# A change to a kernel

A Trainium2 kernel in raw Bass. Each change is traced through the code before it is run; then its result is given, and at the end why.

## The inputs

From the reference program:

~~~python
D_MODEL = 1024
BATCH = 1
SEQ = 512
DEPTH = 1
MEM_LEN = 256
D_MIX = D_MODEL
DN_HEAD_DIM = 128
DN_HEADS = (D_MIX // 2) // DN_HEAD_DIM
D_DN = DN_HEADS * DN_HEAD_DIM
D_RG = D_MIX - D_DN
RG_BLOCKS = 4
RG_BLOCK_W = D_RG // RG_BLOCKS
RG_C = 8.0
CONV_WIDTH = 4
CHUNK = 64
XA_HEADS = 4
XA_HEAD_DIM = D_MODEL // XA_HEADS
N_EXPERTS = 32
TOP_K = 4
D_FF = D_MODEL
SWIGLU_LIMIT = 7.0
SWIGLU_ALPHA = 1.702
MOE_BLOCK = 128
EPS = 1e-6
kernel_name = "hybrid_deltanet_rglru_memxattn_moe"
~~~

The reference program's inputs, by name, type and shape:

~~~text
x: float32 [1, 512, 1024]
mem: float32 [1, 256, 1024]
norm_mix: float32 [1, 1024]
w_in: float32 [1, 1024, 3080]
dn_conv: float32 [1, 4, 1536]
dn_a_log: float32 [1, 4]
dn_dt_bias: float32 [1, 4]
dn_norm: float32 [1, 128]
rg_conv: float32 [1, 4, 512]
rg_conv_b: float32 [1, 512]
rg_w_a: float32 [1, 4, 128, 128]
rg_b_a: float32 [1, 4, 128]
rg_w_x: float32 [1, 4, 128, 128]
rg_b_x: float32 [1, 4, 128]
rg_lambda: float32 [1, 512]
w_out: float32 [1, 1024, 1024]
norm_cross: float32 [1, 1024]
norm_mem: float32 [1, 1024]
w_cq: float32 [1, 1024, 1024]
w_ckv: float32 [1, 1024, 2048]
w_co: float32 [1, 1024, 1024]
norm_moe: float32 [1, 1024]
w_router: float32 [1, 1024, 32]
b_router: float32 [1, 32]
w_gate: float32 [1, 32, 1024, 1024]
b_gate: float32 [1, 32, 1024]
w_up: float32 [1, 32, 1024, 1024]
b_up: float32 [1, 32, 1024]
w_down: float32 [1, 32, 1024, 1024]
b_down: float32 [1, 32, 1024]
norm_final: float32 [1024]
~~~

## The kernel

This version passes the check below. Parts that the changes do not touch are left out, as marked.

~~~python
import math
from contextlib import ExitStack
import concourse.bass as bass
from concourse import mybir
ALU = mybir.AluOpType
ACT = mybir.ActivationFunctionType
AX_X = mybir.AxisListType.X
F32 = mybir.dt.float32
BF16 = mybir.dt.bfloat16
F32R = mybir.dt.float32r
I32 = mybir.dt.int32
U32 = mybir.dt.uint32
P = 128
EPS = 1e-6
GELU_C = 0.7978845608028654
def build_layer(nc, x, mem, norm_mix, w_in, dn_conv, dn_a_log, dn_dt_bias, dn_norm, rg_conv, rg_conv_b,
# ... lines 17 to 19 left out
    T, D = x.shape[1], x.shape[2]
    NT = T // P
    KT = D // P
    HALF = KT // 2
    H = dn_a_log.shape[1]
    M = mem.shape[1]
    MT = M // P
    XH = 4
    XD = D // XH
# ... lines 29 to 35 left out
    GU = 2 * KT
    SPLIT = GU + KT
# ... lines 38 to 46 left out
    with ExitStack() as ctx:
        def sb(name, shape, dt=F32):
            return ctx.enter_context(nc.sbuf_tensor(name, shape, dt))
        def sem(name):
            return ctx.enter_context(nc.semaphore(name))
        ps = ctx.enter_context(nc.psum_tensor("ps", [P, 8, 512], F32))
        def quarters(bank):
            return ps[:, bank, :].rearrange("p (c f) -> p c f", c=4)
        resid = sb("resid", [P, NT, D])
        with ExitStack() as early:
            early.enter_context(nc.sbuf_tensor("ring_first", [P, 2, KT, D], F32))
            wf = early.enter_context(nc.sbuf_tensor("wf", [P, 2, 2, D], F32R))
            act_lo = early.enter_context(nc.sbuf_tensor("act_lo", [P, KT, T], F32R))
        ring = sb("ring", [P, 3, KT, D])
        ident = sb("ident", [P, P])
# ... lines 62 to 77 left out
        with ExitStack() as front_only:
            xn = front_only.enter_context(nc.sbuf_tensor("xn", [P, 2, D], F32))
# ... lines 80 to 83 left out
            chan = dense.enter_context(nc.sbuf_tensor("chan", [P, 24, T], F32))
        with ExitStack() as attention:
            act_hi = attention.enter_context(nc.sbuf_tensor("act_hi", [P, KT, T], F32R))
            attention.enter_context(nc.sbuf_tensor("chan_first", [P, 8, T], F32))
# ... lines 88 to 134 left out
        nmx = cols(8)
# ... lines 136 to 179 left out
        mem_in, mk_mm, mk_evac = sem("mem_in"), sem("mk_mm"), sem("mk_evac")
        q_evac = sem("q_evac")
        sc_mm, mx_ready, ex_ready, p_ready, pt_mm, pt_evac = (sem(n) for n in ("sc_mm", "mx_ready", "ex_ready", "p_ready", "pt_mm", "pt_evac"))
        o_mm, co_mm, h2_ready = sem("o_mm"), sem("co_mm"), sem("h2_ready")
# ... lines 184 to 193 left out
        wfh_ready, wfl_ready, wf_used, ah_ready, al_ready = (sem(n) for n in ("wfh_ready", "wfl_ready", "wf_used", "ah_ready", "al_ready"))
# ... lines 195 to 210 left out
        F_OUT = 3 * KT
        F_CK = F_OUT + 4 * HALF
        F_CV = F_CK + KT
        F_CQ = F_CV + 2 * HALF
        F_CO = F_CQ + KT
        N_CO = 4 * HALF
# ... lines 217 to 223 stand in the diff
            if f < F_OUT:
                return f // KT
            return W_OUT if f < F_CK else W_CK if f < F_CV else W_CV if f < F_CQ else W_CQ if f < F_CO else W_CO
        def order_of(f):
            return (OUT_ORDER, F_OUT) if f < F_CK else (CV_ORDER, F_CV) if f < F_CQ else (CO_ORDER, F_CO)
        def pair_of(f):
# ... lines 230 to 232 left out
        def by_rows(f):
            return F_OUT <= f < F_CK or F_CV <= f < F_CQ or f >= F_CO
        def piece(f):
# ... lines 236 to 238 left out
            _, n, kp, _ = pair_of(f)
            return w[:, 2 * kp:2 * kp + 2, n * 512:(n + 1) * 512]
        def parts_of(f, part):
            return wf[:, f % 2, part].rearrange("p (k c) -> p k c", k=2 if by_rows(f) else KT)
        def used(f):
# ... lines 244 to 247 left out
            if by_rows(f) and pair_of(f)[3]:
                first = order_of(f)[1]
                done, before = (out_mm, 0) if first == F_OUT else (mk_mm, KT) if first == F_CV else (co_mm, 0)
                return done, before + 2 * len([g for g in range(first, f + 1) if pair_of(g)[3]])
            return wf_used, len([g for g in range(F_OUT, f + 1) if not (F_CK <= g < F_CV or by_rows(g) and pair_of(g)[3])])
# ... lines 253 to 256 left out
        A_MEM = A_DN + MT
        A_H1 = A_MEM + NT
# ... lines 259 to 273 left out
        def _(sp):
# ... lines 275 to 277 left out
            for m in range(NF):
# ... lines 279 to 284 left out
                for h in range(2):
                    s = 2 * SLOT[m] + h
                    sp.dma_start(ring[:, SLOT[m], HALF * h:HALF * (h + 1), :], FRONT[m][h]).then_inc(w_in_slot[s], 16)
# ... lines 288 to 302 left out
            sp.wait_ge(pt_mm, 2 * NT)
            sp.dma_start(gain_row, norm_moe.to_broadcast([P, D])).then_inc(gain_in, 16)
            def rows_out(t):
                sp.wait_ge(xn_ready, 2 * NT + MT + t + 1)
# ... lines 307 to 311 left out
            sp.wait_ge(wfl_ready, F_CO)
# ... lines 313 to 315 left out
            sp.wait_ge(wfl_ready, F_END)
# ... lines 317 to 325 left out
            with sp.Fori(0, n_more) as n:
                e = sp.value_load(experts[0:1, bass.ds(n + 1, 1)], min_val=0, max_val=E - 1)
                for j in range(3):
                    sp.wait_ge(lo_ready, n * SPLIT + (KT * j + KT))
                    sp.dma_start(matrix_at(j), expert_w[j][bass.ds(e, 1)].rearrange("o h p k n -> (o p) h k n"))\
                        .then_inc(w_in_slot[2 * ((GM + j) % 3)], 16)
            sp.wait_ge(lo_ready, n_more * SPLIT + HALF)
# ... lines 333 to 343 left out
        def _(pool):
# ... lines 345 to 360 left out
            for t in (0, 2):
                ts = slice(t * P, (t + 1) * P)
                pool.wait_ge(ah_ready, t + 1)
                pool.tensor_tensor(act_lo[:, :, ts], chan[:, 0:8, ts], act_hi[:, :, ts], ALU.subtract).then_inc(al_ready, 1)
# ... lines 365 to 375 left out
            for j in range(22):
                if j + 2 >= F_POOL:
                    pool.wait_ge(wfl_ready, j + 2)
                    pool.wait_ge(wfh_ready, j + 3)
                    pool.tensor_tensor(parts_of(j + 2, 1), piece(j + 2), parts_of(j + 2, 0), ALU.subtract).then_inc(wfl_ready, 1)
# ... lines 381 to 522 left out
        def _(act):
# ... lines 524 to 551 left out
            def piece_hi(f):
                m = matrix_of(f)
                if f in (0, KT, 2 * KT, F_OUT, F_CK, F_CV, F_CQ, F_CO):
                    act.wait_ge(w_in_slot[2 * SLOT[m]], 16 * FILL[m])
                    act.wait_ge(w_in_slot[2 * SLOT[m] + 1], 16 * FILL[m])
                if f >= 2:
                    act.wait_ge(*used(f - 2))
                act.activation(parts_of(f, 0), piece(f), ACT.Copy).then_inc(wfh_ready, 1)
# ... lines 560 to 596 left out
            def sums_of(j):
                act.wait_ge(l2_done, j + 1)
                act.activation(chan[:, 16 + j], ps[:, 6 + j % 2], ACT.Copy).then_inc(l2_evac, 1)
            for j in range(24):
# ... lines 601 to 616 left out
                if j in (11, 14):
                    i = (11, 14).index(j)
                    act.wait_ge(l2_evac, 4 * i + 4)
                    act.activation(chan[:, 16 + 4 * i:20 + 4 * i], chan[:, 16 + 4 * i:20 + 4 * i], ACT.Sqrt, scale=float(P) if i == 0 else 1.0,
                                   bias=sp_in[:, 0:1] if i == 0 else eps_t).then_inc(norm_ready, 1)
# ... lines 622 to 624 left out
                if j >= 20:
# ... lines 626 to 632 left out
                    act.activation(extra[:, 6 + j % 2], extra[:, 6 + j % 2], ACT.Tanh, scale=GELU_C).then_inc(tanh_ready, 1)
                if 2 <= j < 10:
                    square_of(j - 2)
                if j == 1:
                    act.wait_ge(bias_split, 1)
                    act.activation(b_hi, b_f, ACT.Copy).then_inc(bias_split, 1)
# ... lines 639 to 641 left out
            act.activation(egp, gp, ACT.Exp).then_inc(kdf_ready, 1)
            def q_decay(h):
# ... lines 644 to 646 left out
                act.activation(q_m[:, h % 2], ps[:, h], ACT.Exp).then_inc(decay_ready, 1)
            for h in range(H):
                act.wait_ge(split_ready, h + 1)
                act.activation(a_m[:, h], a_m[:, h], ACT.Exp, scale=-1.0).then_inc(decay_ready, 1)
                act.activation(qkt[:, h], qkt[:, h], ACT.Exp).then_inc(decay_ready, 1)
# ... lines 652 to 654 left out
            act.activation(kdf, kdf, ACT.Exp).then_inc(kdf_ready, 1)
            q_decay(2)
            q_decay(3)
            for n in range(4):
                for g in range(2):
                    act.wait_ge(gate_mm, 2 * n + g + 1)
                    r = (R_BA if g == 0 else R_BX) + n
                    act.activation(act_t[:, 4 * g + n], ps[:, g], ACT.Sigmoid, bias=par[:, r:r + 1]).then_inc(ri_ready, 1)
            def rg_tanh(n):
                act.wait_ge(bx_ready, n + 1)
                act.activation(act_t[:, 4 + n], act_t[:, n], ACT.Tanh, scale=nrate[:, n:n + 1]).then_inc(rt_ready, 1)
            def rg_exp(n):
                act.wait_ge(rt_ready, n + 1)
                act.activation(act_t[:, n], act_t[:, n], ACT.Exp, scale=rate[:, n:n + 1]).then_inc(rt_ready, 1)
            def rg_hi(n):
                act.wait_ge(rg_done, n + 1)
                act.activation(act_hi[:, n], chan[:, 20 + n], ACT.Copy).then_inc(ah_ready, 1)
            for h in range(H):
                act.wait_ge(x1t_done, h + 1)
                act.activation(y_m[:, h], ps[:, X1_BANK[h]], ACT.Copy).then_inc(y1_ready, 1)
            for i in range(24):
# ... lines 676 to 680 left out
                act.activation(q_m[:, i % 2], ps[:, 3 * (i % 2)], ACT.Copy).then_inc(qm_ready, 1)
                if 2 <= i < 22:
                    act.wait_ge(x1t_done, H + i - 1)
                    act.activation(x_m[:, (i - 2) % 4], ps[:, 3 * (i % 2) + 2], ACT.Copy).then_inc(x_lev, 1)
# ... lines 685 to 689 left out
                if i in (4, 7, 10, 13):
                    n = i // 3 - 1
                    act.wait_ge(mult_in, n + 1)
                    act.activation(act_t[:, 4 + n], act_t[:, 4 + n], ACT.Sqrt, scale=2.0).then_inc(mult_ready, 1)
                if i in (16, 19, 22):
                    rg_hi(i // 3 - 5)
            for h in range(H):
                act.wait_ge(wt_done, h + 1)
                act.activation(chan[:, 4 + h], ps[:, 6 + h % 2], ACT.Copy, scale=-1.0).then_inc(wt_ready, 1)
            for c in range(NT):
                for h in range(H):
# ... lines 701 to 703 left out
                    act.activation(vnew[:, h * P:(h + 1) * P], ps[:, h % 2, 0:P], ACT.Copy).then_inc(vn_ready, 1)
# ... lines 705 to 708 left out
            for h in range(H):
# ... lines 710 to 714 left out
                act.activation(onrm(h), ps[:, h % 2], ACT.Sqrt, scale=1.0 / P, bias=eps_t).then_inc(orms_ready, 1)
            for h in range(H):
                for i in ((), (4, 5), (6,), (7,))[h]:
                    piece_hi(F_OUT + i)
                act.wait_ge(dn_done, h + 1)
                act.activation(act_hi[:, (6, 7, 4, 5)[h]], chan[:, 12 + h], ACT.Copy).then_inc(ah_ready, 1)
            s = NT
            memf = chan[:, 0:4, :].rearrange("p a t -> p (a t)").rearrange("p (m d) -> p m d", m=MT)
            for i in range(2 * HALF, 4 * HALF):
                piece_hi(F_OUT + i)
# ... lines 725 to 728 left out
            for m in range(MT):
                ms = slice(m * P, (m + 1) * P)
                act.wait_ge(tr_evac, 2 * (NT + m + 1))
                act.activation(mem_hi[:, :, ms], mem_t[:, :, ms], ACT.Copy).then_inc(ah_ready, 1)
            def norm_h1(t):
                norm_rows(resid[:, t], NT + MT + t, [(h1_ready, (3, 4, 7, 8)[t])])
            def h1_hi(t):
                normed_hi(NT + MT + t, chan[:, 16:24])
            def v_copy(i):
                act.wait_ge(mk_mm, 9 + i)
                act.activation(extra[:, 4 + i // 2 + 2 * (i % 2)], ps[:, i], ACT.Copy).then_inc(mk_evac, 1)
            piece_hi(F_CK)
            piece_hi(F_CK + 1)
            for i in range(KT):
                act.wait_ge(mk_mm, i + 1)
                act.activation(extra[:, 0:4, :].rearrange("p a t -> p (a t)")[:, i * M:(i + 1) * M], ps[:, i % 4, 0:M], ACT.Copy).then_inc(mk_evac, 1)
                piece_hi(F_CK + i + 2)
                if i in (0, 2):
                    norm_h1(i // 2)
            for i in range(KT):
                piece_hi(F_CV + i + 2)
# ... lines 750 to 753 left out
                    norm_h1(i + 1)
                elif i == 3:
                    v_copy(0)
                    v_copy(1)
                elif i == 4:
                    h1_hi(2)
# ... lines 760 to 789 stand in the diff
                link(act.activation(sq_scr, resid[:, t], ACT.Square, accum_out=ss[:, s:s + 1]))
                act.activation(rms[:, s:s + 1], ss[:, s:s + 1], ACT.Sqrt, scale=1.0 / D, bias=eps_t).then_inc(stat_ready, 1)
            def half_h2(t):
                s = 2 * NT + MT + t
                act.wait_ge(h2_ready, 3 + t)
                link(act.activation(sq_scr[:, 0:512], resid[:, t, 0:512], ACT.Square, accum_out=ss[:, s:s + 1]))
                link(act.activation(rms[:, s:s + 1], ss[:, s:s + 1], ACT.Identity, scale=1.0 / D, bias=eps_t))
            def rest_h2(t):
                s = 2 * NT + MT + t
                act.wait_ge(h2_ready, 5 + t)
                link(act.activation(sq_scr[:, 512:D], resid[:, t, 512:D], ACT.Square, accum_out=ss[:, s:s + 1]))
                act.activation(rms[:, s:s + 1], ss[:, s:s + 1], ACT.Sqrt, scale=1.0 / D, bias=rms[:, s:s + 1]).then_inc(stat_ready, 1)
            def scaled_h2(t):
                s = 2 * NT + MT + t
                act.wait_ge(rows_ready, t + 1)
                act.wait_ge(rstd_ready, s + 1)
                act.activation(row_buf[t], row_buf[t], ACT.Copy, scale=rstd[:, s:s + 1]).then_inc(xn_ready, 1)
            def hi(c, block=None):
                m = (GM + c // KT) % 3
                k = c % KT
                if c % KT == 0:
                    slot = 2 * m
                    act.wait_ge(w_in_slot[slot], base[m] + 16 if block is None else block * 16 + (base[m] + 16))
# ... lines 813 to 819 stand in the diff
                    norm_h2(c // 2 - 4)
                if c in (11, 13):
                    scaled_h2((c - 11) // 2)
            half_h2(2)
            half_h2(3)
# ... lines 825 to 830 left out
            act.wait_ge(co_mm, 8)
# ... lines 832 to 834 left out
            act.activation(gates[:], gates[:], ACT.Exp).then_inc(gexp_ready, 1)
# ... lines 836 to 842 left out
            act.activation(x_hi[:, 0:512], xt[:, 0:512], ACT.Copy).then_inc(x0_hi, 1)
            act.wait_ge(xgt_done, 1)
            act.activation(x_hi[:, 512:D], xt[:, 512:D], ACT.Copy).then_inc(xhi_ready, 1)
            act.wait_ge(codes_ready, 1)
            n_more = act.value_load(nblocks[0:1, 1:2], min_val=E - 1, max_val=MAXB - 4)
            def expert_hi(n, last=False):
# ... lines 849 to 851 left out
                act.wait_ge(split_used, n * SPLIT + KT)
                act.activation(gs, ps[:, 0:2, :].rearrange("p b f -> p (b f)"), ACT.Sigmoid, scale=1.702).then_inc(sg_ready, 1)
# ... lines 854 to 856 left out
                for i in range(2):
                    act.wait_ge(hidt_done, n * 2 + (i + 1))
                    act.activation(hid_hi[:, i * 512:(i + 1) * 512], ps[:, 2 + i], ACT.Copy).then_inc(hidhi_ready, 1)
                act.wait_ge(xgt_done, n + 2)
                if not last:
                    act.activation(x_hi[:], xt, ACT.Copy).then_inc(xhi_ready, 1)
                else:
                    act.activation(g_stack, ps[0:3 * E, 6, :], ACT.Copy).then_inc(xhi_ready, 1)
# ... lines 865 to 867 left out
            def scaled_rows(n, dst):
                act.wait_ge(gate_in, n * 16 + 16)
                for i in range(2):
                    act.wait_ge(*((down_done, n + 1) if i == 0 else (split_used, n * SPLIT + SPLIT)))
                    act.activation(dst[:, i * 512:(i + 1) * 512], ps[:, 4 + i], ACT.Copy, scale=gate_sb[:]).then_inc(y_ready, 1)
            with act.Fori(0, n_more) as n:
                expert_hi(n)
                for c in range(NSPLIT):
# ... lines 876 to 880 left out
                    act.activation(split_w(c, 0), ring[:, GM, c], ACT.Copy).then_inc(hi_ready, 1)
            expert_hi(n_more, last=True)
            act.wait_ge(gain_in, 16 * 4)
            act.wait_ge(split_used, n_more * SPLIT + (SPLIT - NSPLIT + 1))
            act.activation(bd_parts[0:3 * E], bd_rows[0:3 * E], ACT.Copy).then_inc(bias_split, 1)
            scaled_rows(n_more, x_hi)
            for t in range(NT):
# ... lines 888 to 891 left out
                act.activation(rms[:, t:t + 1], ss[:, t:t + 1], ACT.Sqrt, scale=1.0 / D, bias=eps_t).then_inc(stat_ready, 1)
        @block.tensor
        def _(pe):
# ... lines 895 to 905 left out
            def fill_wait(n, bank):
                for _ in range(n):
                    pe.matmul(ps[:, bank, 0:2 * P], sel[:, 0], sel[:, :, :].rearrange("p j f -> p (j f)"), start=True, stop=True)
            pe.wait_ge(sel_ready, 1)
            fill_wait(40, 1)
            pe.wait_ge(consts_ready, 3)
            for t in range(NT):
# ... lines 913 to 921 left out
                if t == 0:
                    pe.wait_ge(par_in, 16 * 11)
                    pe.transpose(ps[:, 0, 0:P], par_rows[:], ident[:]).then_inc(par_t, 1)
# ... lines 925 to 935 left out
            def by_channels(f, o, a_hi=act_hi, a_lo=act_lo):
                for k in range(KT):
                    for w, a in ((0, a_hi), (1, a_hi), (0, a_lo)):
                        last = pe.matmul(o, parts_of(f, w)[:, k], a[:, k], start=(k == 0 and w == 0 and a is a_hi),
                                         stop=(k == KT - 1 and a is a_lo))
                return last
            for j in range(24):
                pe.wait_ge(al_ready, NT)
                pe.wait_ge(wfl_ready, j + 1)
# ... lines 945 to 1079 left out
            def by_tokens(f, banks, done, a_hi=act_hi, a_lo=act_lo):
                tp, n, kp, final = pair_of(f)
                order, f0 = order_of(f)
                first = order.index((tp, n, kp)) == min(i for i, o in enumerate(order) if o[:2] == (tp, n))
                rows = (6, 4, 0, 2)[kp] if f0 == F_OUT else 2 * kp
                pe.wait_ge(wfl_ready, f + 1)
                for b in range(2):
                    ts = slice((2 * tp + b) * P, (2 * tp + b + 1) * P)
                    for kk in range(2):
                        for a, w in ((a_hi, 0), (a_hi, 1), (a_lo, 0)):
                            last = pe.matmul(ps[:, banks[b]], a[:, rows + kk, ts], parts_of(f, w)[:, kk],
                                             start=(first and kk == 0 and a is a_hi and w == 0),
                                             stop=(final and kk == 1 and a is a_lo))
                    if final:
                        last.then_inc(done, 1)
                if not final:
                    last.then_inc(wf_used, 1)
            def mixer_out(i):
                tp, n = OUT_ORDER[i][:2]
                by_tokens(F_OUT + i, OUT_BANKS[tp, n], out_mm)
            for h in range(H):
# ... lines 1101 to 1104 left out
                if h == 1:
                    pe.wait_ge(s_ready, 4 * (NT - 1))
                    pe.wait_ge(al_ready, A_RG)
# ... lines 1108 to 1111 left out
            for i in range(2, 4 * HALF):
                if i in (4, 6):
                    pe.wait_ge(onorm_ready, i - 2)
                if i in (8, 9):
                    pe.wait_ge(al_ready, A_DN + 2 * (i - 9))
                if i == 14:
                    for m in range(MT):
                        transposes(NT + m, 2 * m)
                mixer_out(i)
            pe.wait_ge(al_ready, A_MEM)
            for i in range(KT):
                if i >= 4:
                    pe.wait_ge(mk_evac, i - 3)
                pe.wait_ge(wfl_ready, F_CK + i + 1)
                by_channels(F_CK + i, ps[:, i % 4, 0:M], mem_hi, mem_lo).then_inc(mk_mm, 1)
            pe.wait_ge(h1_ready, 8)
            for i in range(2 * HALF):
                if i % HALF == 0:
                    transposes(NT + MT + i // 2)
                    transposes(NT + MT + i // 2 + 1)
                    pe.wait_ge(mk_evac, 6 + i // 2)
                n = i // HALF
# ... lines 1134 to 1175 stand in the diff
                for k in range(4):
                    last = pe.transpose(quarters(bank)[:, k], resid[:, t, (4 * b + k) * P:(4 * b + k + 1) * P], ident[:])
                last.then_inc(tr_done, 1)
            def router(t, b, count):
                pe.wait_ge(tr_evac, 2 * (2 * NT + MT) + count)
                for k in range(4 * b, 4 * b + 4):
                    last = pe.matmul(ps[:, 6 + t % 2, t // 2 * E:(t // 2 + 1) * E], chan[:, 16 + k, t * P:(t + 1) * P], w_rt[:, k],
# ... lines 1183 to 1191 stand in the diff
                        h2_transposes(0, 1, 5, 0)
                    if (g, kp) == (4, 3):
                        h2_transposes(1, 0, 6, 0)
                        h2_transposes(1, 1, 7, 0)
                    if (g, kp) == (6, 1):
                        pe.wait_ge(iota_ready, 1)
                        router(0, 0, 4)
                        router(0, 1, 4)
                    if (g, kp) == (6, 2):
# ... lines 1201 to 1204 left out
                    if (g, kp) == (6, 3):
# ... lines 1206 to 1208 left out
                    by_tokens(F_CO + HALF * (g // 2) + kp, (g % 4, g % 4 + 1), co_mm)
# ... lines 1210 to 1213 left out
            fill_wait(12, 1)
# ... lines 1215 to 1219 left out
            pe.wait_ge(xn_ready, 3 * NT + MT)
            for b in range(2):
                for k in range(4):
                    for t in range(NT):
                        rk = row_buf[t][:, (4 * b + k) * P:(4 * b + k + 1) * P]
                        last = pe.matmul(quarters(6 + b)[:, k], rk, oh_first[:, t], start=(t == 0), stop=(t == NT - 1))
                last.then_inc(x0_mm if b == 0 else xgt_done, 1)
            def gathered_transposes(halves=(0, 1)):
                for b in halves:
                    for k in range(4):
                        last = pe.transpose(quarters(6 + b)[:, k], xg[:, (4 * b + k) * P:(4 * b + k + 1) * P], ident[:])
# ... lines 1231 to 1239 left out
            pe.matmul(ps[0:1, 4, 0:N_MORE], extra[:, 7, 484:485], ident[:, 0:N_MORE], start=True, stop=True).then_inc(tab_mm, 1)
# ... lines 1241 to 1249 left out
            def expert(n, last_block=False):
# ... lines 1251 to 1257 left out
                for j in range(2):
                    for k in range(KT if j == 0 else KT - 3):
                        c = KT * j + k
                        pe.wait_ge(lo_ready, n * SPLIT + (c + 1))
# ... lines 1262 to 1268 left out
                for i in range(2):
                    for c in range(GU - 3, GU):
                        if i == 0:
                            pe.wait_ge(lo_ready, n * SPLIT + (c + 1))
# ... lines 1273 to 1295 left out
                for k in range(KT):
                    c = GU + k
                    pe.wait_ge(lo_ready, n * SPLIT + (c + 1))
                    if k % HALF == 0:
                        pe.wait_ge(hidhi_ready, n * 2 + (k // HALF + 1))
                    for xp, part in ((hid_hi, 0), (hid_hi, 1), (hid_lo, 0)):
                        if xp is hid_lo and k % HALF == 0:
                            pe.wait_ge(hidlo_ready, n * 2 + (k // HALF + 1))
# ... lines 1304 to 1337 left out
        def _(dve):
# ... lines 1339 to 1348 left out
            def evac_t(s, gain, dst, first=None):
                for b in range(2):
# ... lines 1351 to 1353 left out
                    dve.tensor_tensor(dst(b), quarters(bank), g, ALU.mult).then_inc(tr_evac, 1)
            dve.wait_ge(consts_ready, 3)
            dve.tensor_copy(sel[:], extra[:, 7, 0:2 * P].rearrange("p (j f) -> p j f", j=2)).then_inc(sel_ready, 1)
            def piece_lo(f):
                dve.wait_ge(wfh_ready, f + 1)
                dve.tensor_tensor(parts_of(f, 1), piece(f), parts_of(f, 0), ALU.subtract).then_inc(wfl_ready, 1)
# ... lines 1360 to 1445 left out
            for h in range(H):
# ... lines 1447 to 1450 left out
                dve.tensor_tensor(kdf[:, 4 * h:4 * h + 4].unsqueeze(2), quarters(h)[:, :, P - 1:P], g4, ALU.subtract).then_inc(kd_in, 1)
# ... lines 1452 to 1456 left out
            def first_level(h):
                dve.wait_ge(as_ready, h + 1)
                dve.tensor_tensor(quart(x_m[:, h]), ident[:].unsqueeze(1).to_broadcast([P, 4, P]), quart(as_m[:, h % 2]), ALU.subtract).then_inc(x1_ready, 1)
            for h in range(H):
# ... lines 1461 to 1469 left out
                dve.tensor_tensor(quart(qkt[:, h]), quarters(5), quart(qkt[:, h]), ALU.mult).then_inc(kk_evac, 1)
# ... lines 1471 to 1474 left out
                dve.tensor_tensor(quart(kdec[:, h]), quarters(6), bc(kdf), ALU.mult).then_inc(kk_evac, 1)
                dve.wait_ge(kk_done, 4 * h + 4)
                dve.tensor_tensor(quart(chan[:, 8 + h]), quarters(7), bc(beta), ALU.mult).then_inc(kk_evac, 1)
# ... lines 1478 to 1480 left out
            for i in range(24):
# ... lines 1482 to 1484 left out
                dve.tensor_tensor(y_m[:, h], y_m[:, h], ps[:, 3 * (i % 2) + 1], ALU.subtract).then_inc(y_lev, 1)
# ... lines 1486 to 1523 left out
            dve.wait_ge(ah_ready, A_RG)
            dve.tensor_tensor(act_lo[:, 0:4], chan[:, 20:24], act_hi[:, 0:4], ALU.subtract).then_inc(al_ready, 4)
# ... lines 1526 to 1532 left out
            for h in range(H):
                dve.wait_ge(ah_ready, A_RG + h + 1)
                k = (6, 7, 4, 5)[h]
                dve.tensor_tensor(act_lo[:, k], chan[:, 12 + h], act_hi[:, k], ALU.subtract).then_inc(al_ready, 1)
# ... lines 1537 to 1542 left out
            for i in range(2 * HALF, 4 * HALF):
                piece_lo(F_OUT + i)
                if i in (9, 11):
                    recip_rms(s + i // 2 - 4)
                tp, n, kp, final = pair_of(F_OUT + i - 1)
                if final:
                    for b in range(2):
                        add_resid(g, out_mm, h1_ready, 2 * tp + b, n, OUT_BANKS[tp, n][b])
                        g += 1
            mem_t = chan[:, 4:8, :].rearrange("p a t -> p (a t)").rearrange("p (k m) -> p k m", k=KT)
            for m in range(MT):
                evac_t(s + m, R_MEM, lambda b: mem_t[:, 4 * b:4 * b + 4, m * P:(m + 1) * P], 2 * m)
            for m in range(MT):
                ms = slice(m * P, (m + 1) * P)
                dve.wait_ge(ah_ready, A_DN + m + 1)
                dve.tensor_tensor(mem_lo[:, :, ms], mem_t[:, :, ms], mem_hi[:, :, ms], ALU.subtract).then_inc(al_ready, 1)
            piece_lo(F_CK)
            for b in range(2):
                add_resid(g + b, out_mm, h1_ready, 2 + b, 1, OUT_BANKS[1, 1][b])
            s += MT
            piece_lo(F_CK + 1)
            def evac_h1(t):
                evac_t(s + t, R_CROSS, lambda b: chan[:, 16 + 4 * b:20 + 4 * b, t * P:(t + 1) * P])
            for i in range(KT):
                piece_lo(F_CK + i + 2)
# ... lines 1568 to 1571 left out
            for i in range(KT):
                piece_lo(F_CV + i + 2)
                if i == 0:
                    normed_lo(0, A_MEM + 1, chan[:, 16:24])
                    normed_lo(1, A_MEM + 2, chan[:, 16:24])
                elif i < 3:
                    recip_rms(s + i + 1)
                elif i == 3:
                    evac_h1(2)
                    evac_h1(3)
# ... lines 1582 to 1603 stand in the diff
                dve.tensor_copy(chan[:, 16 + 4 * b:20 + 4 * b, t * P:(t + 1) * P], quarters(bank)).then_inc(tr_evac, 1)
            def lo(c, count):
                dve.wait_ge(hi_ready, count)
                dve.tensor_tensor(split_w(c, 1), ring[:, (GM + c // KT) % 3, c % KT], split_w(c, 0), ALU.subtract).then_inc(lo_ready, 1)
            lg = extra[:, 4, 0:NT * E].rearrange("p (t e) -> p t e", t=NT)
            top = extra[:, 5, 0:64]
# ... lines 1610 to 1623 left out
            def choose(tiles):
# ... lines 1625 to 1630 left out
                a, z = tiles[0], tiles[-1] + 1
                link(dve.tensor_copy(topf[:, 8 * a:8 * z], topi[:, 8 * a:8 * z]))
                for t in tiles:
                    last = dve.tensor_tensor(oh[:, t], ef[:, 0:E].unsqueeze(1).to_broadcast([P, TOPK, E]),
                                             tf4[:, t].unsqueeze(2).to_broadcast([P, TOPK, E]), ALU.is_equal)
                link(last)
# ... lines 1637 to 1647 stand in the diff
                    recip_rms(S2 + c // 2 - 4)
                if c == 9:
                    evac_h2(0, 0, 4, 1)
                    evac_h2(0, 1, 5, 2)
                if c == 10:
                    evac_h2(1, 0, 6, 3)
# ... lines 1654 to 1663 left out
            lo(0, 1)
            lo(1, 2)
            for b in range(2):
                add_resid(6 + b, co_mm, h2_ready, 2 + b, 1, 2 + b)
# ... lines 1668 to 1674 left out
            dve.tensor_tensor(gates[:], t4[:, :, 0:4], t4[:, :, 0:1].to_broadcast([P, NT, TOPK]), ALU.subtract).then_inc(top_ready, 1)
# ... lines 1676 to 1682 left out
            lo(2, 3)
# ... lines 1684 to 1717 left out
            dve.tensor_tensor(x_lo[:, 0:512], xt[:, 0:512], x_hi[:, 0:512], ALU.subtract)
            dve.wait_ge(xhi_ready, 1)
            dve.tensor_tensor(x_lo[:, 512:D], xt[:, 512:D], x_hi[:, 512:D], ALU.subtract).then_inc(xlo_ready, 1)
# ... lines 1721 to 1727 left out
            lo(4, 5)
# ... lines 1729 to 1737 left out
            lo(5, 6)
            dve.wait_ge(codes_ready, 1)
            n_more = dve.value_load(nblocks[0:1, 1:2], min_val=E - 1, max_val=MAXB - 4)
            def gate_table():
# ... lines 1742 to 1753 left out
                for c in range(2):
                    ins = dve.tensor_copy(g_parts[:, :, E * c:E * (c + 1)].bitcast(F32R), g_parts[:, :, 2 * E:3 * E])
                link(ins)
                dve.tensor_tensor(g_parts[:, :, 2 * E:3 * E], g_parts[:, :, 2 * E:3 * E], g_parts[:, :, 0:E], ALU.subtract).then_inc(iota_ready, 1)
            def expert_lo(n, last=False):
                for c in range(NSPLIT, 13):
# ... lines 1760 to 1766 stand in the diff
                    if i == 0:
                        dve.wait_ge(up_half, n + 1)
                        dve.wait_ge(gs_ready, n + 1)
                    else:
                        dve.wait_ge(split_used, n * SPLIT + GU)
# ... lines 1772 to 1777 stand in the diff
                    if i == 0:
                        lo(19, n * SPLIT + 20)
                lo(20, n * SPLIT + 21)
                lo(21, n * SPLIT + 22)
                if not last:
                    dve.wait_ge(xhi_ready, n + 2)
                    dve.tensor_tensor(x_lo[:], xt, x_hi[:], ALU.subtract).then_inc(xlo_ready, 1)
                for c in range(22, SPLIT):
                    lo(c, n * SPLIT + (c + 1))
            with dve.Fori(0, n_more) as n:
                expert_lo(n)
                for c in range(NSPLIT):
                    lo(c, n * SPLIT + (SPLIT + c + 1))
# ... lines 1791 to 1793 left out
            dve.tensor_tensor(bd_parts[E:2 * E], bd_rows[E:2 * E], bd_parts[E:2 * E], ALU.subtract).then_inc(bias_split, 1)
            for i in range(2):
                hs = slice(i * 512, (i + 1) * 512)
                dve.wait_ge(y_ready, n_more * 2 + (i + 1))
                dve.scalar_tensor_tensor(out=x_lo[:, hs], in0=ps[:, 4 + i], scalar=gate_sb[:], in1=x_hi[:, hs],
                                         op0=ALU.mult, op1=ALU.subtract).then_inc(ylo_ready, 1)
# ... lines 1800 to 1835 left out
~~~

## The check

Each version is built for the chip and then run in the instruction-level simulator with its race detector on. The run must end, and the outputs must be finite and agree with the reference within bounds. A version can fail by a data race, a semaphore race, a deadlock, NaN or inf, wrong values, a read of memory that it has not written, or a refusal by the build. The simulator fills memory that was never written with NaN and refuses most reads of bytes that still belong to an earlier tile. The race detector takes semaphore waits and drains, with what follows from them, as order. Queue order serves between TensorE's matmuls and transposes, except in the row-tile case below; on another engine it does not order a compute instruction's write after an earlier compute instruction's read, whatever the distance. It also counts as data races, when nothing orders them, two engines on one PSUM bank and 32-partition quadrant, reads included; two matmuls from different row tiles of one tiling mode into one bank and quadrant; and two Pool instructions in which different Q7 cores both read or both write the same 16 partitions, the cores being counted from each operand's start partition. A wait on an engine's compute instruction covers its earlier compute instructions. Most reads of SBUF or PSUM bytes last written under another tensor's name are refused, padding included.

## Change 1, to the kernel above

~~~diff
--- before.py
+++ after.py
@@ -217,7 +217,8 @@
         F_END = F_CO + N_CO
         OUT_ORDER = [(tp, n, kp) for kps in ((2, 3), (0, 1)) for tp in range(2) for n in range(2) for kp in kps]
         CV_ORDER = [(0, n, kp) for n in range(2) for kp in range(4)]
-        CO_ORDER = [(tp, n, kp) for tp in range(2) for n in range(2) for kp in range(4)]
+        CO_ORDER = ([(0, 0, 0), (0, 0, 1), (0, 0, 2), (0, 1, 0), (0, 0, 3), (0, 1, 1), (0, 1, 2), (0, 1, 3)]
+                    + [(1, n, kp) for n in range(2) for kp in range(4)])
         FREE = {W_RXY: (wfl_ready, KT), W_OUT: (wfl_ready, 2 * KT), W_CK: (wfl_ready, F_OUT), W_CV: (wfl_ready, F_CK),
                 W_CQ: (wfl_ready, F_CV), W_CO: (wfl_ready, F_CQ)}
         def matrix_of(f):
@@ -760,30 +761,50 @@
                     h1_hi(3)
             v_copy(2)
             v_copy(3)
-            for i in range(8):
+            def query_copy(i):
                 act.wait_ge(*used(F_CQ + i))
-                act.activation(chan[:, i], ps[:, i % 4], ACT.Copy).then_inc(q_evac, 1)
+                act.activation(chan[:, i], ps[:, i % 2], ACT.Copy).then_inc(q_evac, 1)
                 piece_hi(F_CQ + i + 2)
-            def pt_copies(t):
-                for b in range(2):
-                    act.wait_ge(pt_mm, 2 * t + b + 1)
-                    act.activation(chan[:, 8 + 4 * b:12 + 4 * b, t * P:(t + 1) * P], quarters(4 + b), ACT.Copy).then_inc(pt_evac, 1)
-            for t in range(NT):
-                act.wait_ge(mx_ready, t + 1)
-                if t >= 2:
-                    act.wait_ge(pt_mm, 2 * (t - 1))
-                pr = xn[:, t % 2].rearrange("p (h m) -> p h m", h=XH)
-                scv = ps[:, 2 * (t % 2):2 * (t % 2) + 2, :].rearrange("p b (g m) -> p (b g) m", g=2)
-                for h in range(XH):
-                    c = 4 * (t % 2) + h
-                    act.activation(pr[:, h], scv[:, h], ACT.Exp, scale=XD ** -0.5, bias=nmx[:, c:c + 1],
+            def exps(h):
+                act.wait_ge(mx_ready, h + 1)
+                if h >= 2:
+                    act.wait_ge(pt_mm, 2 * (h - 1))
+                pr = xn[:, h % 2].rearrange("p (t m) -> p t m", t=NT)
+                scv = ps[:, 2:4, :].rearrange("p b (g m) -> p (b g) m", g=2)
+                for t in range(NT):
+                    c = 4 * (h % 2) + t
+                    act.activation(pr[:, t], scv[:, t], ACT.Exp, scale=XD ** -0.5, bias=nmx[:, c:c + 1],
                                    accum_out=rsum[:, c:c + 1]).then_inc(ex_ready, 1)
-                if t >= 1:
-                    pt_copies(t - 1)
-            pt_copies(NT - 1)
-            for i in range(8):
-                act.wait_ge(o_mm, i + 1)
-                act.activation(act_hi[:, i], ps[:, 6 + i % 2], ACT.Copy).then_inc(ah_ready, 1)
+            def prob_copies(h):
+                for m in range(MT):
+                    act.wait_ge(pt_mm, 2 * h + m + 1)
+                    act.activation(chan[:, 8 + 2 * h + m], ps[:, 4 + m], ACT.Copy).then_inc(pt_evac, 1)
+            def value_hi(h):
+                for i in (2 * h, 2 * h + 1):
+                    act.wait_ge(o_mm, i + 1)
+                    act.activation(act_hi[:, i], ps[:, 6 + i % 2], ACT.Copy).then_inc(ah_ready, 1)
+            for i in range(3):
+                query_copy(i)
+            exps(0)
+            query_copy(3)
+            query_copy(4)
+            prob_copies(0)
+            exps(1)
+            query_copy(5)
+            query_copy(6)
+            prob_copies(1)
+            exps(2)
+            query_copy(7)
+            value_hi(0)
+            value_hi(1)
+            prob_copies(2)
+            exps(3)
+            piece_hi(F_CO + 2)
+            value_hi(2)
+            piece_hi(F_CO + 3)
+            prob_copies(3)
+            piece_hi(F_CO + 4)
+            value_hi(3)
             def norm_h2(t):
                 s = 2 * NT + MT + t
                 act.wait_ge(h2_ready, (3, 4, 7, 8)[t])
@@ -813,7 +834,7 @@
                 act.activation(split_w(c, 0), ring[:, m, k], ACT.Copy).then_inc(hi_ready, 1)
             def hi_free(c, n):
                 act.wait_ge(split_used, n * SPLIT + (c - NSPLIT + 1))
-            for c in range(N_CO):
+            for c in range(3, N_CO):
                 if c < N_CO - 2:
                     piece_hi(F_CO + c + 2)
                 if c in (8, 10):
@@ -1134,42 +1155,67 @@
                 by_tokens(F_CV + i, (2 * n, 2 * n + 1), mk_mm, mem_hi, mem_lo)
             s = 2 * NT + MT
             pe.wait_ge(al_ready, A_H1)
-            for i in range(8):
-                pe.wait_ge(mk_evac, 9 + i) if i < 4 else pe.wait_ge(q_evac, i - 3)
-                pe.wait_ge(wfl_ready, F_CQ + i + 1)
-                by_channels(F_CQ + i, ps[:, i % 4]).then_inc(wf_used, 1)
             kt_m = extra[:, 0:4, :].rearrange("p a t -> p (a t)").rearrange("p (i m) -> p i m", i=8)
             v_m = extra[:, 4:8, :].rearrange("p a t -> p (a t)").rearrange("p (m d) -> p m d", m=MT)
-            pe.wait_ge(q_evac, 8)
-            def prob_transposes(t):
-                pe.wait_ge(p_ready, t + 1)
-                for b in range(2):
-                    if t >= 1:
-                        pe.wait_ge(pt_evac, 2 * (t - 1) + b + 1)
-                    for i in range(4):
-                        c = 4 * b + i
-                        last = pe.transpose(quarters(4 + b)[:, i], xn[:, t % 2, c * P:(c + 1) * P], ident[:])
-                    last.then_inc(pt_mm, 1)
-            for t in range(NT):
-                if t >= 2:
-                    pe.wait_ge(ex_ready, 4 * (t - 1))
-                for h in range(XH):
-                    o = ps[:, 2 * (t % 2) + h // 2, (h % 2) * M:(h % 2 + 1) * M]
+            def query(i):
+                pe.wait_ge(mk_evac, 11 + i) if i < 2 else pe.wait_ge(q_evac, i - 1)
+                pe.wait_ge(wfl_ready, F_CQ + i + 1)
+                by_channels(F_CQ + i, ps[:, i % 2]).then_inc(wf_used, 1)
+            def scores(h):
+                pe.wait_ge(q_evac, 2 * h + 2)
+                if h > 0:
+                    pe.wait_ge(ex_ready, 4 * h)
+                for t in range(NT):
+                    o = ps[:, 2 + t // 2, (t % 2) * M:(t % 2 + 1) * M]
                     for k in range(2):
                         last = pe.matmul(o, chan[:, 2 * h + k, t * P:(t + 1) * P], kt_m[:, 2 * h + k], start=(k == 0), stop=(k == 1))
                 last.then_inc(sc_mm, 1)
-                if t >= 1:
-                    prob_transposes(t - 1)
-            fill_wait(20, 6)
-            prob_transposes(NT - 1)
-            pe.wait_ge(pt_evac, 2 * NT)
-            for i in range(8):
-                if i >= 2:
-                    pe.wait_ge(al_ready, A_H1 + i - 1)
-                for m in range(2):
-                    last = pe.matmul(ps[:, 6 + i % 2], v_m[:, m, i * P:(i + 1) * P], chan[:, 8 + 2 * (i // 2) + m], start=(m == 0), stop=(m == 1))
-                last.then_inc(o_mm, 1)
-            pe.wait_ge(al_ready, A_H1 + KT)
+            def prob_transposes(h):
+                pe.wait_ge(p_ready, h + 1)
+                pr = xn[:, h % 2].rearrange("p (t m) -> p t m", t=NT)
+                for m in range(MT):
+                    if h >= 1:
+                        pe.wait_ge(pt_evac, 2 * (h - 1) + m + 1)
+                    for t in range(NT):
+                        last = pe.transpose(quarters(4 + m)[:, t], pr[:, t, m * P:(m + 1) * P], ident[:])
+                    last.then_inc(pt_mm, 1)
+            def values(h):
+                pe.wait_ge(pt_evac, 2 * h + 2)
+                for i in (2 * h, 2 * h + 1):
+                    if i >= 2:
+                        pe.wait_ge(al_ready, A_H1 + i - 1)
+                    for m in range(MT):
+                        last = pe.matmul(ps[:, 6 + i % 2], v_m[:, m, i * P:(i + 1) * P], chan[:, 8 + 2 * h + m], start=(m == 0), stop=(m == 1))
+                    last.then_inc(o_mm, 1)
+            def cross_out(i):
+                tp, n, kp = CO_ORDER[i]
+                pe.wait_ge(al_ready, A_H1 + 2 * kp + 2)
+                by_tokens(F_CO + i, (2 * n, 2 * n + 1), co_mm)
+            for i in range(3):
+                query(i)
+            scores(0)
+            query(3)
+            query(4)
+            scores(1)
+            prob_transposes(0)
+            query(5)
+            query(6)
+            scores(2)
+            prob_transposes(1)
+            query(7)
+            values(0)
+            values(1)
+            scores(3)
+            prob_transposes(2)
+            cross_out(0)
+            values(2)
+            cross_out(1)
+            prob_transposes(3)
+            cross_out(2)
+            values(3)
+            pe.wait_ge(ex_ready, 4 * XH)
+            for i in range(3, 8):
+                cross_out(i)
             def h2_transposes(t, b, bank, count):
                 pe.wait_ge(h2_ready, (2 if t < 2 else 6) + t % 2 + 1 if b == 1 else (4 if t < 2 else 5 + t % 2))
                 pe.wait_ge(tr_evac, 2 * (2 * NT + MT) + count)
@@ -1183,9 +1229,8 @@
                                      start=(k == 0), stop=(k == KT - 1))
                 if b == 1:
                     last.then_inc(lg_mm, 1)
-            for g in range(0, 8, 2):
-                if g >= 4:
-                    pe.wait_ge(h2_ready, g - 2)
+            for g in range(4, 8, 2):
+                pe.wait_ge(h2_ready, g - 2)
                 for kp in range(HALF):
                     if (g, kp) == (4, 2):
                         h2_transposes(0, 0, 4, 0)
@@ -1582,22 +1627,45 @@
                 elif i == 4:
                     normed_lo(2, A_MEM + 3, chan[:, 16:24])
                     normed_lo(3, A_MEM + 4, chan[:, 16:24])
-            for i in range(8):
-                piece_lo(F_CQ + i + 2)
             s += NT
-            for t in range(NT):
-                o = 4 * (t % 2)
-                scv = ps[:, 2 * (t % 2):2 * (t % 2) + 2, :].rearrange("p b (g m) -> p (b g) m", g=2)
-                dve.wait_ge(sc_mm, t + 1)
+            def maxima(h):
+                o = 4 * (h % 2)
+                scv = ps[:, 2:4, :].rearrange("p b (g m) -> p (b g) m", g=2)
+                dve.wait_ge(sc_mm, h + 1)
                 link(dve.tensor_reduce(mx[:, o:o + 4], scv, AX_X, ALU.max))
                 dve.tensor_scalar(nmx[:, o:o + 4], mx[:, o:o + 4], -(XD ** -0.5), None, ALU.mult).then_inc(mx_ready, 1)
-                dve.wait_ge(ex_ready, 4 * t + 4)
+            def shares(h):
+                o = 4 * (h % 2)
+                dve.wait_ge(ex_ready, 4 * h + 4)
                 link(dve.reciprocal(rinv[:, o:o + 4], rsum[:, o:o + 4]))
-                pr = xn[:, t % 2].rearrange("p (h m) -> p h m", h=XH)
+                pr = xn[:, h % 2].rearrange("p (t m) -> p t m", t=NT)
                 dve.tensor_tensor(pr, pr, rinv[:, o:o + 4].unsqueeze(2).to_broadcast([P, 4, M]), ALU.mult).then_inc(p_ready, 1)
-            for i in range(8):
-                dve.wait_ge(ah_ready, A_H1 + i + 1)
-                dve.tensor_tensor(act_lo[:, i], ps[:, 6 + i % 2], act_hi[:, i], ALU.subtract).then_inc(al_ready, 1)
+            def value_lo(h):
+                for i in (2 * h, 2 * h + 1):
+                    dve.wait_ge(ah_ready, A_H1 + i + 1)
+                    dve.tensor_tensor(act_lo[:, i], ps[:, 6 + i % 2], act_hi[:, i], ALU.subtract).then_inc(al_ready, 1)
+            for i in (2, 3, 4):
+                piece_lo(F_CQ + i)
+            maxima(0)
+            shares(0)
+            piece_lo(F_CQ + 5)
+            piece_lo(F_CQ + 6)
+            maxima(1)
+            shares(1)
+            piece_lo(F_CQ + 7)
+            piece_lo(F_CO)
+            maxima(2)
+            shares(2)
+            piece_lo(F_CO + 1)
+            value_lo(0)
+            value_lo(1)
+            maxima(3)
+            shares(3)
+            piece_lo(F_CO + 2)
+            value_lo(2)
+            piece_lo(F_CO + 3)
+            piece_lo(F_CO + 4)
+            value_lo(3)
             S2 = 2 * NT + MT
             def evac_h2(t, b, bank, count):
                 dve.wait_ge(tr_done, 2 * S2 + count)
@@ -1637,11 +1705,11 @@
                 for t in tiles:
                     last = dve.tensor_reduce(mask[:, t], oh[:, t].rearrange("p k e -> p e k"), AX_X, ALU.add)
                 link(last)
-            for c in range(N_CO):
+            for c in range(3, N_CO):
                 if c < N_CO - 2:
                     piece_lo(F_CO + c + 2)
-                if c % HALF == HALF - 1 and c < N_CO - 1:
-                    q = c // HALF
+                if c in (4, 7, 11):
+                    q = c // HALF - (c == 4)
                     for b in range(2):
                         add_resid(2 * q + b, co_mm, h2_ready, 2 * (q // 2) + b, q % 2, (2 * q + b) % 4)
                 if c in (8, 10):
@@ -1760,7 +1828,7 @@
                     lo(c, n * SPLIT + (c + 1))
                 dve.wait_ge(sg_ready, n + 1)
                 dve.tensor_tensor(gs, ps[:, 0:2, :].rearrange("p b f -> p (b f)"), gs, ALU.mult).then_inc(gs_ready, 1)
-                for c in range(13, 19):
+                for c in range(13, 18):
                     lo(c, n * SPLIT + (c + 1))
                 for i in range(2):
                     hs = slice(i * 512, (i + 1) * 512)
@@ -1772,6 +1840,7 @@
                     dve.tensor_scalar(up[:, hs], ps[:, 2 + i], 8.0, -6.0, ALU.min, ALU.max).then_inc(up_ready, 1)
                     dve.wait_ge(up_ready, n * 2 + (i + 1))
                     dve.scalar_tensor_tensor(out=hid[:, hs], in0=gs[:, hs], scalar=CLIP, in1=up[:, hs], op0=ALU.min, op1=ALU.mult).then_inc(hid_ready, 1)
+                lo(18, n * SPLIT + 19)
                 for i in range(2):
                     dve.wait_ge(hidhi_ready, n * 2 + (i + 1))
                     dve.tensor_tensor(hid_lo[:, i * 512:(i + 1) * 512], ps[:, 2 + i], hid_hi[:, i * 512:(i + 1) * 512], ALU.subtract).then_inc(hidlo_ready, 1)
~~~

### Trace

1. Hunks in order.
- `CO_ORDER`: (0,1,0) now precedes (0,0,3).
- Act: attention goes head by head. It touches `chan` 0–15, `xn`, banks 0–7, `q_evac`, `mx_ready`, `ex_ready`, `pt_evac` and `ah_ready`.
- Act: the `N_CO` loop starts at 3.
- PE: `query`, `scores`, `prob_transposes`, `values` and `cross_out` are interleaved. Queries use banks 0–1, scores 2–3, transposes 4–5, values 6–7. `fill_wait(20, 6)` goes.
- PE: the last loop runs g = 4 and 6.
- DVE: `maxima`, `shares` and `value_lo` are interleaved with `piece_lo`.
- DVE: `add_resid` moves to c = 4, 7, 11.
- DVE: expert `lo(18)` moves after the `hid` loop.

2. Piece sequences. DVE runs F_CQ+2..4, 5, 6, 7, F_CO, +1, +2, +3, +4, then c = 3 gives +5. On Act, `query_copy(i)` gives F_CQ+2..F_CO+1, then +2, +3, +4, then c = 3 gives +5. Both are consecutive with no repeats, so `wfh_ready` and `wfl_ready` keep their counts. PE takes CO pieces 0,1,2,3..7, then `F_CO + HALF * (g // 2) + kp` = 8..15. The orders agree.

3. Does `CO_ORDER` upset flags or counts? `first` takes the minimum index per (tp, n): 0 for (0,0) and 3 for (0,1). The body of `pair_of` is left out; its fourth value marks each group's last piece, by the use in `stop` and `used`. The last pieces are indices 4, 7, 11, 15, with kp 3 as before. `used(F_CO+4)` is then `co_mm` ≥ 2 and `used(F_CO+3)` is a `wf_used` count, matching `by_tokens`. The two open groups lie in banks 0–1 and 2–3, so one group's `start` does not clear the other's bits; the Trainium skill's PSUM page limits that clearing to one bank.

4. Banks 0–1. `query(0)` waits `mk_evac` 11 and `query(1)` waits 12, so all four V copies have left banks 0–3 before scores. `query(2)` waits `q_evac` 1 (bank 0 copied) and `query(7)` waits 6 (copy 5, bank 1). `cross_out(0)` follows `scores(3)`, which waited `q_evac` 8. Every reader is ordered.

5. Banks 2–3. `scores(1)` waits `ex_ready` 4. Those Exps followed `mx_ready` 1, which followed the linked reduce, so the DVE read is covered transitively. `scores(3)` waits 12. `cross_out(3)`, the first into banks 2–3, follows `pe.wait_ge(ex_ready, 4 * XH)` = 16. Closed by that line.

6. Banks 4–7. `prob_transposes(h)` waits `pt_evac` 2(h−1)+m+1, the copy of the same bank. For h = 0, `al_ready` A_H1 stands for the last `normed_lo`, past the evacuations. `values` with i = 2 waits A_H1+1, DVE's read of bank 6; i = 7 waits A_H1+6, its read of bank 7 at i = 5. The later h2 transposes into 4–7 follow `pt_evac` 8 and `cross_out(4)`, whose wait is A_H1+8. No overlap.

7. Does `value_hi(0)` overwrite `act_hi` still needed by queries? Each query reads all eight k of `act_hi` and `act_lo`. On Act, `value_hi(0)` follows `query_copy(7)`, whose `act.wait_ge(*used(F_CQ + i))` waits for query 7's last matmul. DVE writes `act_lo` only after `ah_ready` from that same point. Safe, despite the early values.

8. Layout. Score bank 2+t//2, half t%2, reads back as `scv[:, t]`. `xn` is viewed as (t, m); transposing `pr[:, t, m*P:(m+1)*P]` into quarter t gives 128 keys by 512 tokens, copied to `chan[8+2h+m]`. `values` multiplies `v_m[:, m, i*P..]` by that chunk, i = 2h, 2h+1. The softmax sum and reciprocal are per (token, head). `chan` 0–7 is written by `q_evac` 2h+2 before `scores(h)`, and `chan[8+2h+m]` by `pt_evac` 2h+2 before `values(h)`. Values hold.

9. Two-deep scratch. `exps(2)` writes `xn[0]` and `rsum` 0–3 after `pt_mm` 2, which followed `p_ready` 1 from `shares(0)`. `maxima(2)` rewrites `mx` and `nmx` 0–3 after `sc_mm` 3; PE had waited `ex_ready` 8, which depends on `mx_ready` 2. So same-engine write-after-read on DVE has a wait. `rinv` in `shares(2)` waits `ex_ready` 12, which needs `pt_mm` 2. SP's wait `pt_mm` 2*NT = 8 still means every transpose out of `xn`, and hence every score, is done.

10. Deadlock, first part. Queries 0–2 go through copies 0–2 and pieces 2–4. `scores(0)` needs `q_evac` 2; `maxima(0)`, `exps(0)`, `shares(0)` follow. Queries 3 and 4 need pieces 3 and 4, already made. Copies 3 and 4 feed pieces 5 and 6; `scores(1)` needs `q_evac` 4 and `ex_ready` 4. Transposes 0, copies 0 and `exps(1)` proceed. Queries 5 and 6 run, copies 5 and 6 give pieces 7 and F_CO, `scores(2)` needs `q_evac` 6 and `ex_ready` 8. Transposes 1, `prob_copies(1)`, `exps(2)`, query 7 and copy 7 run.

11. Deadlock, tail. `values(1)` needs A_H1+1 and +2. DVE reaches `value_lo(0)` after `shares(2)` and piece F_CO+1, fed by copy 7. `value_hi(1)`, `value_lo(1)`, `scores(3)`, `prob_transposes(2)` and `prob_copies(2)` run; `exps(3)` needs `mx_ready` 4. `piece_hi(F_CO + 2)` needs `cross_out(0)`, with A_H1+2. `values(2)` needs `pt_evac` 6 and A_H1+4. `piece_hi(F_CO + 3)` needs `cross_out(1)`, with A_H1+4. Transposes 3 need `p_ready` 4, given before DVE's piece +2. `cross_out(2)` needs A_H1+6 and piece +2; `piece_hi(F_CO + 4)` then passes. `values(3)` needs `pt_evac` 8. `cross_out(4)` needs `value_lo(3)`. No cycle.

12. Residuals. c = 4 gives q = 0, c = 7 gives 1, c = 11 gives 2. Banks are (0,1), (2,3), (0,1), as PE uses. PE g = 4 waits `h2_ready` 2, produced at c = 4 from `co_mm` 1 and 2, and g = 6 waits 4, produced at c = 7. Visible conditions on c in these loops all exceed 3.

13. Expert. The up product needs `lo_ready` to chunk 15 (GU = 16); chunk 18 belongs to the down product, after `hid`. Between old and new place DVE waits `up_half`, `gs_ready`, `up_ready` and `split_used` n*SPLIT+16, none of which needs chunk 18. Count 19 still precedes `lo(19)`. Act's own ordering there is partly left out, but `lo(18)` waits only for hi 19, as before, at a later point.

14. The riskiest new access is the early write to `act_hi` beside the queries, closed by `used(F_CQ + 7)` in `query_copy(7)`. No fault survives; the remaining doubt is the unseen `pair_of` body and aliases. The forecast is a pass.

Verdict before the run: it passes the check (chance of passing: 88 in 100).

### Result

The version passed the check. It also gave the right result on a Trainium2 chip.

## Why change 1 passed

A near version failed with a data race:

~~~text
RaceCondition: Single-core race (core 0)
WRITE(act_hi) without proper synchronization with prior op READ(act_hi) which is PE instruction #1864, but this WRITE is only synchronized with PE instructions through #1860.
Prior Instruction I-4106 :  PE Matmult out=[dt.float32@ps_set+512:[[4096, 128], [1, 512]]] in=[dt.float32r@act_hi_set:[[4096, 128], [1, 512]], dt.float32r@wf_set+3072:[[4096, 128], [1, 128]]] start_tensor_calc=False stop_tensor_calc=False tile_size=(128, 128) tile_position=(0, 0) 
[cut]
~~~

From that version to this one:

~~~diff
--- before.py
+++ after.py
@@ -795,6 +795,6 @@
             prob_copies(1)
             exps(2)
+            query_copy(7)
             value_hi(0)
-            query_copy(7)
             value_hi(1)
             prob_copies(2)
@@ -1203,6 +1203,6 @@
             scores(2)
             prob_transposes(1)
+            query(7)
             values(0)
-            query(7)
             values(1)
             scores(3)
@@ -1657,6 +1657,6 @@
             maxima(2)
             shares(2)
+            piece_lo(F_CO + 1)
             value_lo(0)
-            piece_lo(F_CO + 1)
             value_lo(1)
             maxima(3)
~~~

The easiest place to break is the reuse of `act_hi` and `act_lo`. Head 0's values are written over the queries' moving operands, and `by_channels` reads all eight k of both in every query.

In the passing version PE issues `query(7)` before `values(0)`. `value_hi(0)` also comes after `query_copy(7)`, whose `act.wait_ge(*used(F_CQ + i))` waits for query 7's closing increment. `value_lo(0)` waits for `ah_ready` from that point on.

The near version had `values(0)` before `query(7)` and `value_hi(0)` before `query_copy(7)`. The first write of `value_hi(0)` then waited only on `o_mm` 1, which covers `values(0)`'s first chunk and nothing later.

The message fits this. `ps_set+512` is bank 1, query 7's bank. `wf_set+3072` is slot 1, part 1, the slot of the odd piece F_CQ+7 = 63. `act_hi_set` at offset 0 is k = 0. Counting four matmuls on from #1860 gives the second chunk's two, then query 7's first two, so #1864 is its last read of `act_hi[:, 0]`. The message names only a write to `act_hi`; the printed write to k = 0 at that point is the first one of `value_hi(0)`, and moving query 7 and its copy ahead of it removed the race.

The rule comes from the message and the stated check: a wait on a compute instruction covers that instruction and earlier compute instructions on that engine, not later ones. The result also held on the chip.

The trace in hindsight. The forecast was right. Step 7 decided it: it asked whether `value_hi(0)` overwrites operands that queries still read, and closed it with `query_copy(7)`'s wait, the order that the near version lacked. Step 14 ranked the same access as the riskiest. Step 3 rested on the left-out body of `pair_of`, and step 13 on Act lines partly left out. The pass settles both doubts for this version, with the deadlock walk of steps 10 and 11.

To carry over. When a stage is interleaved with the one before it and writes its results into that stage's operand buffer, check that the wait before the first such write covers the last matmul that reads the buffer, not just the matmul that produced the result.
